# Earlier start of the first layer-0 output-projection tile: new buffers for that tile, and output-weight rounding moved to the Pool engine

A Trainium2 kernel in raw Bass, reviewed for correctness before it was run.

## The reference

~~~python
import jax, jax.numpy as jnp
from jax import lax
import numpy as np
D_MODEL = 1024
BATCH = 1
SEQ = 2048
DEPTH = 2
CTX_LEN = 256
GRID_W = 64
N_MIXERS = 2
HGRN_HEADS = 8
HGRN_HEAD_DIM = D_MODEL // HGRN_HEADS
HGRN_WIDTH = HGRN_HEADS * HGRN_HEAD_DIM
CHUNK = 64
POOL_WINDOWS = (2, 4, 8, 16)
POOL_WIDTH = D_MODEL
POOL_GROUPS = len(POOL_WINDOWS)
POOL_GROUP_DIM = POOL_WIDTH // POOL_GROUPS
N_HGRN_LAYERS = (DEPTH + 1) // 2
N_POOL_LAYERS = DEPTH // 2
EPS = 1e-6
kernel_name = 'hybrid_hgrn2_pool_prefix_dit'
def rmsnorm(x, w):
    xf = x.astype(jnp.float32)
    y = xf * lax.rsqrt(jnp.mean(xf * xf, axis=-1, keepdims=True) + EPS)
    return (y * w.astype(jnp.float32)).astype(x.dtype)
def _adaln(cond, w, b):
    mod = jax.nn.silu(cond) @ w + b
    return jnp.split(mod[:, None, :], 3, axis=-1)
def lower_bounds(logits):
    lg = jnp.concatenate([logits, jnp.zeros_like(logits[:1])], axis=0).astype(jnp.float32)
    p = jax.nn.softmax(lg, axis=0)
    return jnp.cumsum(p, axis=0)[: logits.shape[0]]
def _heads(a):
    b, t, _ = a.shape
    return a.reshape(b, t, HGRN_HEADS, HGRN_HEAD_DIM).transpose(0, 2, 1, 3)
def _chunk(a):
    b, h, t, d = a.shape
    return a.reshape(b, h, t // CHUNK, CHUNK, d)
def _inter_chunk_states(k_c, v_c, b_c, s0):
    b_last = b_c[:, :, :, -1]
    k_end = k_c * jnp.exp(b_last[:, :, :, None, :] - b_c)
    u = jnp.einsum('bhnck,bhncv->bhnkv', k_end, v_c)
    decay = jnp.exp(b_last)
    def step(s, inp):
        d_n, u_n = inp
        return d_n[..., None] * s + u_n, s
    s_final, s_prev = lax.scan(step, s0, (jnp.moveaxis(decay, 2, 0), jnp.moveaxis(u, 2, 0)))
    return jnp.moveaxis(s_prev, 0, 2), s_final
def gla_forward(q, k, v, log_f, s0):
    b, h, t, _ = q.shape
    q_c, k_c, v_c = _chunk(q), _chunk(k), _chunk(v)
    b_c = jnp.cumsum(_chunk(log_f), axis=3)
    s_prev, _ = _inter_chunk_states(k_c, v_c, b_c, s0)
    o_inter = jnp.einsum('bhnck,bhnkv->bhncv', q_c * jnp.exp(b_c), s_prev)
    b_mid = b_c[:, :, :, CHUNK // 2 - 1:CHUNK // 2]
    a = jnp.einsum('bhnck,bhnsk->bhncs', q_c * jnp.exp(b_c - b_mid), k_c * jnp.exp(b_mid - b_c))
    a = jnp.where(jnp.tril(jnp.ones((CHUNK, CHUNK), dtype=bool)), a, 0.0)
    o_intra = jnp.einsum('bhncs,bhnsv->bhncv', a, v_c)
    return (o_inter + o_intra).reshape(b, h, t, -1)
def gla_final_state(k, v, log_f, s0):
    k_c, v_c = _chunk(k), _chunk(v)
    b_c = jnp.cumsum(_chunk(log_f), axis=3)
    _, s_final = _inter_chunk_states(k_c, v_c, b_c, s0)
    return s_final
def _rev(a):
    return jnp.flip(a, axis=2)
def _hgrn2_gates(h, w_in, lb):
    f_f, f_b, i = jnp.split((h @ w_in[:, : 3 * HGRN_WIDTH]).astype(jnp.float32), 3, axis=-1)
    out = []
    for d, f_pre in enumerate((f_f, f_b)):
        f = lb[d] + (1.0 - lb[d]) * jax.nn.sigmoid(f_pre)
        out.append((_heads(1.0 - f), _heads(jnp.log(f))))
    return out[0], out[1], _heads(i)
def hgrn2_final_states(h, w_in, lb):
    (k_f, lf_f), (k_b, lf_b), v = _hgrn2_gates(h, w_in, lb)
    zeros = jnp.zeros(v.shape[:2] + (HGRN_HEAD_DIM, HGRN_HEAD_DIM), jnp.float32)
    s_f = gla_final_state(k_f, v, lf_f, zeros)
    s_b = gla_final_state(_rev(k_b), _rev(v), _rev(lf_b), zeros)
    return s_f, s_b
def hgrn2_mixer(h, w_in, lb, gnorm_w, w_out, s0_f, s0_b):
    bsz, t, _ = h.shape
    (k_f, lf_f), (k_b, lf_b), v = _hgrn2_gates(h, w_in, lb)
    q, z = jnp.split(h @ w_in[:, 3 * HGRN_WIDTH:], 2, axis=-1)
    q = _heads(jax.nn.silu(q).astype(jnp.float32)) * (HGRN_HEAD_DIM ** -0.5)
    o_f = gla_forward(q, k_f, v, lf_f, s0_f)
    o_b = _rev(gla_forward(_rev(q), _rev(k_b), _rev(v), _rev(lf_b), s0_b))
    o = (o_f + o_b).transpose(0, 2, 1, 3)
    o = rmsnorm(o, gnorm_w.reshape(HGRN_HEADS, HGRN_HEAD_DIM))
    o = o.reshape(bsz, t, HGRN_WIDTH).astype(h.dtype) * jax.nn.silu(z)
    return o @ w_out
def _centred_mean(u, w):
    length = u.shape[-2]
    csum = jnp.concatenate([jnp.zeros_like(u[..., :1, :]), jnp.cumsum(u, axis=-2)], axis=-2)
    t = jnp.arange(length)
    lo = jnp.clip(t - w // 2, 0, length)
    hi = jnp.clip(t - w // 2 + w, 0, length)
    s = jnp.take(csum, hi, axis=-2) - jnp.take(csum, lo, axis=-2)
    return s / (hi - lo).astype(u.dtype)[:, None]
def pool_mixer(h, rows, row_len, w_in, w_grp, scale, w_out):
    bsz, t, _ = h.shape
    u, z = jnp.split(h @ w_in, 2, axis=-1)
    ug = u.astype(jnp.float32).reshape(bsz, rows, row_len, POOL_GROUPS, POOL_GROUP_DIM)
    pooled = jnp.stack([_centred_mean(ug[..., g, :], w) for g, w in enumerate(POOL_WINDOWS)], axis=-2) - ug
    y = jnp.einsum('brwgi,gio->brwgo', pooled, w_grp).reshape(bsz, t, POOL_WIDTH) * scale
    return (y.astype(h.dtype) * jax.nn.silu(z)) @ w_out
def setup_inputs(seed: int = 0) -> dict:
    key = jax.random.key(seed)
    ks = jax.random.split(key, 18)
    d, e, g = D_MODEL, HGRN_WIDTH, POOL_GROUP_DIM
    n = jax.random.normal
    return {
        'x': n(ks[0], (BATCH, SEQ, d), jnp.float32),
        'c': n(ks[1], (BATCH, d), jnp.float32),
        'ctx': n(ks[2], (BATCH, CTX_LEN, d), jnp.float32),
        'c_ctx': n(ks[3], (d,), jnp.float32),
        'ada_w': n(ks[4], (DEPTH, d, 3 * d), jnp.float32) * (0.5 * d ** -0.5),
        'ada_b': n(ks[5], (DEPTH, 3 * d), jnp.float32) * 0.02,
        'norm_w': 1.0 + 0.05 * n(ks[6], (DEPTH, d), jnp.float32),
        'hgrn_w_in': n(ks[7], (N_HGRN_LAYERS, d, 5 * e), jnp.float32) * d ** -0.5,
        'hgrn_lb_logits': 0.1 * n(ks[8], (N_HGRN_LAYERS, 2, e), jnp.float32),
        'hgrn_gnorm_w': 1.0 + 0.05 * n(ks[9], (N_HGRN_LAYERS, e), jnp.float32),
        'hgrn_w_out': n(ks[10], (N_HGRN_LAYERS, e, d), jnp.float32) * e ** -0.5,
        'pool_w_in': n(ks[11], (N_POOL_LAYERS, d, 2 * POOL_WIDTH), jnp.float32) * d ** -0.5,
        'pool_w_grp': n(ks[12], (N_POOL_LAYERS, POOL_GROUPS, g, g), jnp.float32) * g ** -0.5,
        'pool_scale': 1.0 + 0.05 * n(ks[13], (N_POOL_LAYERS, POOL_WIDTH), jnp.float32),
        'pool_w_out': n(ks[14], (N_POOL_LAYERS, POOL_WIDTH, d), jnp.float32) * POOL_WIDTH ** -0.5,
        'final_norm_w': 1.0 + 0.05 * n(ks[15], (d,), jnp.float32),
    }
def reference(x, c, ctx, c_ctx, ada_w, ada_b, norm_w, hgrn_w_in, hgrn_lb_logits, hgrn_gnorm_w,
              hgrn_w_out, pool_w_in, pool_w_grp, pool_scale, pool_w_out, final_norm_w):
    rows = x.shape[1] // GRID_W
    lbs = lower_bounds(hgrn_lb_logits)
    h_ctx = ctx
    for i in range(DEPTH):
        is_hgrn = (i % N_MIXERS == 0)
        j = i // N_MIXERS
        ctx_update = any(l % N_MIXERS == 0 for l in range(i + 1, DEPTH))
        shift, scale, gate = _adaln(c, ada_w[i], ada_b[i])
        hx = rmsnorm(x, norm_w[i]) * (1.0 + scale) + shift
        if is_hgrn or ctx_update:
            c_shift, c_scale, c_gate = _adaln(c_ctx[None, :], ada_w[i], ada_b[i])
            hc = rmsnorm(h_ctx, norm_w[i]) * (1.0 + c_scale) + c_shift
        if is_hgrn:
            s_f, s_b = hgrn2_final_states(hc, hgrn_w_in[j], lbs[j])
            x = x + gate * hgrn2_mixer(hx, hgrn_w_in[j], lbs[j], hgrn_gnorm_w[j], hgrn_w_out[j], s_f, s_b)
            if ctx_update:
                zeros = jnp.zeros_like(s_f)
                h_ctx = h_ctx + c_gate * hgrn2_mixer(hc, hgrn_w_in[j], lbs[j], hgrn_gnorm_w[j], hgrn_w_out[j], zeros, zeros)
        else:
            x = x + gate * pool_mixer(hx, rows, GRID_W, pool_w_in[j], pool_w_grp[j], pool_scale[j], pool_w_out[j])
            if ctx_update:
                h_ctx = h_ctx + c_gate * pool_mixer(hc, 1, hc.shape[1], pool_w_in[j], pool_w_grp[j], pool_scale[j], pool_w_out[j])
    return rmsnorm(x, final_norm_w)
_drawn_inputs = setup_inputs
def setup_inputs(seed=0):
    import zlib
    import numpy as np
    out = dict(_drawn_inputs(seed))
    spreads = {}
    factors = {'ctx': 8.0,
     'c_ctx': 8.0,
     'norm_w': 3.191,
     'hgrn_lb_logits': 8.0,
     'hgrn_gnorm_w': 5.732,
     'pool_scale': 6.186}
    for name, (base, spread) in spreads.items():
        noise = np.random.default_rng([zlib.crc32(name.encode()), seed]).standard_normal(out[name].shape)
        drawn = base * np.exp(spread * noise) if base else spread * noise
        out[name] = __import__('jax').numpy.asarray(drawn.astype(out[name].dtype))
    for name, factor in factors.items():
        out[name] = (out[name] * factor).astype(out[name].dtype)
    return out
~~~

## The kernel before

This version passed the check below.

Parts that the change does not touch are left out, as marked.

~~~python
import concourse.bass as bass
from concourse import mybir
from contextlib import ExitStack
FP32 = mybir.dt.float32
FP32R = mybir.dt.float32r
BF16 = mybir.dt.bfloat16
U8 = mybir.dt.uint8
ALU = mybir.AluOpType
ACT = mybir.ActivationFunctionType
P = 128
D = 1024
KT = D // P
SEQ = 2048
CTX = 256
NCOL = CTX + SEQ
BLK = 512
NBLK = SEQ // BLK
HEADS = 8
CHUNK = 64
GRID_W = 64
WINDOWS = (2, 4, 8, 16)
EPS = 1e-6
CLAMP = 2.0 ** 60
R_ADAB, R_NORM, R_GN, R_LB, R_PS, R_C, R_CC, R_ALL = 0, 48, 64, 72, 88, 96, 104, 112
GROUPS = ([("v", "c")] + [("v", b) for b in range(NBLK)] + [("q", b) for b in range(NBLK)]
# ... lines 26 to 28 left out
NG = len(GROUPS)
SLICES = ["v", "q", "f", "b", "z"]
W_COL = {"f": 0, "b": 1, "v": 2, "q": 3, "z": 4}
NS = len(SLICES)
NHALF = 2 * NS
F0 = 9
X0 = 5
NV = 5
NX = NG - X0
NF = 10
NA = 8
LAST_OF = {k: max(i for i, g in enumerate(GROUPS) if g[0] == k) for k in SLICES}
assert NG == 23 and NX == 18
NLATE = 16
LCOL = 4 * D // NLATE
# ... lines 44 to 48 left out
LATE_ADD = 16
LATE_OUT = 18
# ... lines 51 to 56 left out
NCHAIN = chain_steps(NF - 1)
AHEAD = 14
def lat(fi):
    return None if fi in (0, 5) else (fi - 1 if fi < 5 else fi - 2)
CUTS = {0: [(0, 2), (0, 3)], 5: [(0, 4), (0, 5)], 9: [(0, 6), (0, 7)],
        14: [(0, 8), (0, 9)], 19: [(1, 0), (1, 1)]}
RING = 4
def hybrid_kernel(nc, x, ctx, ada_w, ada_late, vecs, w_in, w_out, pool_w_in, pool_w_grp, pool_w_out,
                  final_w, ident_in, mask_in, inv_in, out):
    x1_d = nc.dram_tensor("x1_scratch", (SEQ, D), FP32, kind="Internal").ap()
    gt_d = nc.dram_tensor("gated_scratch", (D, SEQ), FP32, kind="Internal").ap()
    gy_d = nc.dram_tensor("pooled_scratch", (D, SEQ), FP32, kind="Internal").ap()
    gate_d = nc.dram_tensor("gate_scratch", (32, P), FP32, kind="Internal").ap()
    es = ExitStack()
    with es:
# ... lines 72 to 87 left out
        def sem(name):
            return es.enter_context(nc.semaphore(name))
        bank = [es.enter_context(nc.psum_tensor(f"bank{i}", [P, BLK], FP32)) for i in range(8)]
        PJ0, PJ1, TB, AB, U0, U1, OB, MB = range(8)
        MROW = (U0, OB, MB, PJ1)
# ... lines 93 to 171 left out
        w_at = after_h1
        wo_hi0 = place("wo_hi0", [P, KT, D], FP32R)
        wo_lo0 = place("wo_lo0", [P, KT, D], BF16)
        gateb = place("gateb", [P, D], FP32)
        og_bf = place("og_bf", [P, 2, KT, P], BF16)
        xn = place("xn", [P, 2, D], FP32)
        hf1_at = cursor[0]
        hf1 = place("hf1", [P, 2, KT, P], FP32)
        og = place("og", [P, 2, KT, P], FP32)
        og_hi = place("og_hi", [P, 2, KT, P], FP32R)
        og_lo = place("og_lo", [P, 2, KT, P], FP32R)
        xr = place("xr", [P, 3, D], FP32)
        cursor[0] = held
        wo_raw0 = place("wo_raw0", [P, KT, NCOL], FP32)[:, :, CTX + 2 * BLK:CTX + 4 * BLK]
        cursor[0] = hf1_at
        fwb = place("fwb", [P, D], FP32)
        cursor[0] = held
        wo_raw1b = place("wo_raw1b", [P, 4, D], FP32)
        wo_hi1 = place("wo_hi1", [P, KT, D], FP32R)
        wo_lo1 = place("wo_lo1", [P, KT, D], BF16)
        assert cursor[0] <= after_h1
        cursor[0] = w_at
        wo_raw1a = place("wo_raw1a", [P, 4, D], FP32)
        wo_hi, wo_lo = (wo_hi0, wo_hi1), (wo_lo0, wo_lo1)
        def wo_raw(layer, k):
            if layer == 0:
                return wo_raw0[:, k, :]
            return wo_raw1a[:, k, :] if k < 4 else wo_raw1b[:, k - 4, :]
        def slot0(n):
            return hf1_at + (n + 1) * 2 * D * 4
# ... lines 202 to 220 left out
        dd = place("dd", [P, 2, 8, 80], FP32)
        def pw(which, m):
            a, b = {"hi": (pw_hi_a, pw_hi_b), "lo": (pw_lo_a, pw_lo_b), "bf": (pw_bf_a, pw_bf_b)}[which]
            return a[:, m, :, :] if m < 2 else b[:, m - 2, :, :]
# ... lines 225 to 247 left out
        NTL = SEQ // P
# ... lines 249 to 255 left out
        def tile_of(i):
            return 4 * (NBLK - 1 - i // 4) + i % 4
        def bf_ready(e, layer, i):
            if i == 0:
                e.wait_ge(s["obf0_ready"], layer + 1)
            else:
                e.wait_ge(s["obf_ready"], (NTL - 1) * layer + i)
        def load_gated(sp, layer, i):
            n, t = NTL * layer + i, tile_of(i)
            if i >= 2:
                sp.wait_ge(s["olo_ready"], n - 1)
                bf_ready(sp, layer, i - 2)
            if i % 4 == 0:
                b = t // 4
                if layer == 0:
                    sp.wait_ge(s[f"og_out{b}"], 16 * HEADS)
                else:
                    for par in range(2):
                        sp.wait_ge(s[f"gy_out{NBLK * par + b}"], 16 * 2 * 2)
            src = (gt_d, gy_d)[layer]
            sp.dma_start(og[:, i % 2, :, :],
                         src[:, t * P:(t + 1) * P].rearrange("(k p) n -> p k n", p=P)).then_inc(s[f"ot_in{i % 2}"], 16)
        def store_gy(sp, g):
            for n in range(2 * NBLK):
                sp.wait_ge(s["gy_ready"], 2 * NBLK * g + n + 1)
                row = g * 2 * P + (n // NBLK) * P
                b = NBLK - 1 - n % NBLK
                sp.dma_start(gy_d[row:row + P, b * BLK:(b + 1) * BLK],
                             py[:, g % 2, n // NBLK, b, :]).then_inc(s[f"gy_out{NBLK * (g % 2) + b}"], 16)
                if g == 3 and n == NBLK + 1:
                    sp.wait_ge(s["pw_cut"], 32)
                    load_gated(sp, 1, 0)
                    t = tile_of(0)
                    sp.wait_ge(s["p_ready"], 33)
# ... lines 290 to 327 left out
        def _(sp):
# ... lines 329 to 348 left out
            def head(h, first, last):
                for st in range(NG):
                    for dh, m in CUTS.get(st, []):
                        if not (dh and last):
                            load_half(h + dh, m)
                    if first and st == 0:
                        for t in range(8, NT0):
                            load_x0(sp, t)
                    for i in (late_index(st, first, False), late_index(st + 1, first, True)):
                        if i is not None:
                            load_late(h, i)
            heads(sp, head)
            sp.wait_ge(s["proj_done"], (HEADS - 1) * NG + 21)
            for j in range(4):
                sp.dma_start(wo_raw0[:, 2 * j:2 * j + 2, :],
                             w_out[2 * j * P:2 * (j + 1) * P, :].rearrange("(k p) n -> p k n", p=P)
                             ).then_inc(s[f"wo_in{j}"], 16)
            sp.wait_ge(s["x_done"], NX * HEADS)
            load_gated(sp, 0, 0)
            sp.wait_ge(s["o_done"], NA * HEADS)
            sp.wait_ge(s["og_mul"], NBLK * HEADS)
            sp.wait_ge(s["gate_out"], 16)
            sp.dma_start(gateb[:, :], gate_d[0:KT, :].rearrange("(a k) n -> a (k n)", a=1).to_broadcast([P, D])
                         ).then_inc(s["gate_in"], 16)
            for i in range(NTL):
                if i + 1 < NTL:
                    load_gated(sp, 0, i + 1)
                t = tile_of(i)
                if i >= 3:
# ... lines 378 to 381 left out
            def load_slices(g, ms):
                for m in ms:
# ... lines 384 to 388 left out
                    sp.dma_start(pw_raw[:, n % 2, :, :],
                                 pw_v[:, 4 * half:4 * half + 4, col:col + P]).then_inc(s[f"praw_in{n % 2}"], 16)
            sp.wait_ge(s["y_done"], NTL - 1)
            load_slices(0, range(2))
            sp.wait_ge(s["h1_ready"], 2 * NTL)
# ... lines 394 to 408 left out
            for j in range(2):
                sp.dma_start(wo_raw1a[:, 2 * j:2 * j + 2, :], w_out_v[:, 2 * j:2 * j + 2, :]).then_inc(s[f"wo_in{j}"], 16)
            store_gy(sp, 3)
            sp.wait_ge(s["proj_done"], HEADS * NG + 64)
            for j in range(2, 4):
                sp.dma_start(wo_raw1b[:, 2 * j - 4:2 * j - 2, :], w_out_v[:, 2 * j:2 * j + 2, :]
                             ).then_inc(s[f"wo_in{j}"], 16)
            sp.dma_start(gateb[:, :], gate_d[3 * KT:4 * KT, :].rearrange("(a k) n -> a (k n)", a=1).to_broadcast([P, D])
                         ).then_inc(s["gate_in"], 16)
# ... lines 418 to 432 left out
        def _(pool):
# ... lines 434 to 436 left out
            def cut_half(h, m):
# ... lines 438 to 445 left out
                pool.tensor_tensor(w_hi[:, b, :, :], raw, zero_col[:, 0:1].unsqueeze(2).to_broadcast([P, 4, P]),
                                   ALU.add).then_inc(s["w_part"], 1)
                pool.tensor_copy(w_bf[:, b, :, :], raw).then_inc(s["w_part"], 1)
                need(pool, "w_part", 2 * NHALF, h, 2 * m + 1)
                pool.tensor_tensor(w_lo[:, b, :, :], raw, w_hi[:, b, :, :].bitcast(FP32),
                                   ALU.subtract).then_inc(s["w_cut"], 1)
            for m in range(2):
                cut_half(0, m)
            def head(h, first, last):
                for st in range(NG):
# ... lines 456 to 471 left out
                    for dh, m in CUTS.get(st, []):
                        if not (dh and last):
                            cut_half(h + dh, m)
            heads(pool, head)
            def round_gated(layer):
                for i in range(1, NTL):
                    n = NTL * layer + i
                    pool.wait_ge(s[f"ot_in{i % 2}"], 16 * (n // 2 + 1))
                    if i >= 2:
                        pool.wait_ge(s["y_done"], n - 1)
                    if n == 1:
                        pool.wait_ge(s["og_ready"], NBLK * HEADS)
                    pool.tensor_copy(og_bf[:, i % 2, :, :], og[:, i % 2, :, :]).then_inc(s["obf_ready"], 1)
            round_gated(0)
            for n in range(32):
                m = n % 8
                pool.wait_ge(s[f"praw_in{n % 2}"], 16 * (n // 2 + 1))
                if n == 2:
                    pool.wait_ge(s["h1_ready"], 2 * NTL)
                    pool.wait_ge(s["x1_out0"], 16 * len(range(0, NTL, 3)))
                    pool.wait_ge(s["x1_out1"], 16 * len(range(1, NTL, 3)))
                    pool.wait_ge(s["x1_out2"], 16 * len(range(2, NTL, 3)))
                    pool.memset(upad[:, :, :, :], 0.0).then_inc(s["p_ready"], 1)
                if n >= 8:
                    pool.wait_ge(s["proj_done"], HEADS * NG + NBLK * (n // 2 - 4 + 1))
                raw = pw_raw[:, n % 2, :, :]
                pool.tensor_copy(pw("hi", m), raw).then_inc(s["pw_part"], 1)
                pool.tensor_copy(pw("bf", m), raw).then_inc(s["pw_part"], 1)
                pool.wait_ge(s["pw_part"], 2 * n + 1)
                pool.tensor_tensor(pw("lo", m), raw, pw("hi", m).bitcast(FP32),
                                   ALU.subtract).then_inc(s["pw_cut"], 1)
            pool.wait_ge(s["gy_ready"], 32)
            round_gated(1)
        @block.scalar
        def _(act):
# ... lines 507 to 516 left out
            for n in range(2 * KT):
                act.wait_ge(s[f"ada_in{n // 2}"], 16)
                if n >= 4:
                    act.wait_ge(s["mod_done"], n - 3)
                act.activation(ada_hi[:, n % 4, :], ada_sb[:, n // 2, n % 2, :], ACT.Copy).then_inc(s["ahi_ready"], 1)
            act.wait_ge(s["mrow_zero"], 1)
            act.wait_ge(s["mod_done"], 2 * KT)
# ... lines 524 to 531 left out
            def head(h, first, last):
                for st in range(NG):
# ... lines 534 to 537 left out
                    need(act, "proj_done", NG, h, st + 1)
                    pj = bank[PJ0 + st % 2]
                    if kind == "v":
                        need(act, "v_tr", NV, h, st)
                        act.activation(v_t[:, 0:w], pj[:, 0:w], ACT.Copy).then_inc(s["proj_read"], 1)
                    else:
                        xi = st - X0
                        p = xi % 2
                        need(act, "x_done", NX, h, xi - 1)
                        ex = act.activation(xa[:, p, 0:w], pj[:, 0:w], ACT.Exp, scale=-1.0)
                        if kind in "qz":
                            act.activation(xb[:, p, 0:w], pj[:, 0:w], ACT.Copy).then_inc(s["proj_read"], 1)
                        else:
                            ex.then_inc(s["proj_read"], 1)
                    fi = st - 1 - F0
                    if 0 <= fi < NF:
                        p = (fi + 4) % 2
                        fwd = fi < 5
                        n = 4 if fi in (0, 5) else 8
                        bc = xa[:, p, 0:n * CHUNK].rearrange("p (c t) -> p c t", t=CHUNK)
                        need(act, "scanned", NF, h, fi + 1)
                        mid = bc[:, :, CHUNK // 2 - 1] if fwd else bc[:, ::-1, CHUNK // 2]
                        act.activation(em[:, 0:n], mid, ACT.Exp).then_inc(s["small"], 1)
                        need(act, "centred", NF, h, fi + 1)
                        need(act, "small", NF, h, fi + 1)
                        act.activation(xa[:, p, 0:n * CHUNK], xb[:, p, 0:n * CHUNK], ACT.Exp).then_inc(s["e1_ready"], 1)
                        act.activation(kexp(p, n), xb[:, p, 0:n * CHUNK], ACT.Exp, scale=-1.0).then_inc(s["e_ready"], 1)
                    if X0 <= st < NG:
                        xi = st - X0
                        p = xi % 2
# ... lines 568 to 589 left out
                    if 0 <= fi < NF:
# ... lines 591 to 593 left out
                        act.activation(k_tok[:, fi % 2, 0:n, :],
                                       bank[TB][:, 0:n * P].rearrange("p (a b) -> p a b", b=P),
                                       ACT.Copy).then_inc(s["kt_ready"], 1)
                    if last and st == 21:
                        act.wait_ge(s["late_row"], 1)
                        act.dma_start(gate_d, grow[:, :]).then_inc(s["gate_out"], 16)
                    fi = st - (F0 + 4)
                    if 1 <= fi < 5:
                        b = GROUPS[F0 + fi][1]
                        need(act, "o_done", NA, h, fi)
                        need(act, f"og_out{b}", 16, h, 0)
                        act.activation(o_t[:, b, :], bank[OB][:, :], ACT.Copy).then_inc(s["o_read"], 1)
                    if st in (0, 2) and not first:
                        store_gated(act, h, -2 if st == 0 else -1)
# ... lines 608 to 610 left out
                    if 0 <= bi < NBLK:
                        b = NBLK - 1 - bi
                        need(act, "o_read", NA, h, 4 + bi + 1)
                        for j in range(4):
                            if j >= 2:
                                need(act, "sq_ready", 4 * NBLK, h, 4 * bi + j - 1)
                            act.activation(junkh[:, j % 2, :], o_t[:, b, j * P:(j + 1) * P], ACT.Square,
                                           accum_out=hss[:, j:j + 1]).then_inc(s["sq_ready"], 1)
                        need(act, "sq_ready", 4 * NBLK, h, 4 * (bi + 1))
                        need(act, "og_mul", NBLK, h, bi)
                        act.activation(hrs[:, :], hss[:, :], ACT.Ln, scale=1.0 / P, bias=eps[:, 0:1]
                                       ).then_inc(s["rs_ln"], 1)
                        need(act, "rs_ln", NBLK, h, bi + 1)
                        act.activation(hrs[:, :], hrs[:, :], ACT.Exp, scale=-0.5).then_inc(s["rs_ready"], 1)
            def store_gated(act, h, bi):
                b = (NBLK - 1 - bi) % NBLK
                need(act, "og_ready", NBLK, h, bi + 1)
                row = h * P - P if bi < 0 else h * P
                act.dma_start(gt_d[bass.ds(row, P), b * BLK:(b + 1) * BLK], o_t[:, b, :]
                              ).then_inc(s[f"og_out{b}"], 16)
            def kexp(p, n):
                return xb[:, p, 0:n * CHUNK]
            heads(act, head)
            store_gated(act, HEADS, -2)
            def round_tile(layer, i):
                n = NTL * layer + i
                act.wait_ge(s[f"ot_in{i % 2}"], 16 * (n // 2 + 1))
                if i >= 2:
                    act.wait_ge(s["y_done"], n - 1)
                act.activation(og_hi[:, i % 2, :, :], og[:, i % 2, :, :], ACT.Copy).then_inc(s["ohi_ready"], 1)
                if i == 0:
                    act.activation(og_bf[:, 0, :, :], og[:, 0, :, :], ACT.Copy).then_inc(s["obf0_ready"], 1)
            def round_weights(layer, ks):
                for k in ks:
                    act.wait_ge(s[f"wo_in{k // 2}"], 16 * (layer + 1))
                    act.activation(wo_hi[layer][:, k, :], wo_raw(layer, k), ACT.Copy).then_inc(s["wo_cut"], 1)
            act.wait_ge(s["o_done"], NA * HEADS)
            round_weights(0, range(3))
            round_tile(0, 0)
            round_weights(0, range(3, KT))
            store_gated(act, HEADS, -1)
            for i in range(NTL + 1):
                if i + 1 < NTL:
                    round_tile(0, i + 1)
                if i < NTL:
                    t = tile_of(i)
                    act.wait_ge(s["x1_ready"], i + 1)
                    act.dma_start(x1_d[t * P:(t + 1) * P, :], xr[:, i % 3, :]).then_inc(s[f"x1_out{i % 3}"], 16)
                    rms(act, xr[:, i % 3, :], xn[:, i % 2, :], 1, i)
                if i == 1:
                    act.wait_ge(s["set_dve"], 6)
                if i >= 1:
# ... lines 663 to 672 left out
            with act.Fori(0, 2) as pair:
                for par in range(2):
                    g = 2 * pair + par
                    for st in range(4 * NBLK):
                        sl = st // NBLK
                        act.wait_ge(s["proj_done"], HEADS * NG + g * 16 + st + 1)
                        pj = bank[PJ0 + st % 2]
                        if sl < 2:
                            n = st
                            ppool_free(act, g, n)
                            act.activation(upad[:, n % 2, :, 8:8 + GRID_W],
                                           pj[:, :].rearrange("p (r w) -> p r w", w=GRID_W),
                                           ACT.Copy).then_inc(s["proj_read"], 1)
                        else:
                            n = st - 8
                            gy_free(act, g, n)
                            act.activation(pxa[:, n % 2, :], pj[:, :], ACT.Exp, scale=-1.0)
                            act.activation(pxb[:, n % 2, :], pj[:, :], ACT.Copy).then_inc(s["proj_read"], 1)
                            act.wait_ge(s["pclamped"], g * 8 + n + 1)
                            act.activation(pxa[:, n % 2, :], pxa[:, n % 2, :], ACT.Ln, bias=1.0).then_inc(s["pln1p"], 1)
                            act.wait_ge(s["pln1p"], g * 8 + n + 1)
                            act.activation(pxa[:, n % 2, :], pxa[:, n % 2, :], ACT.Exp, scale=-1.0
                                           ).then_inc(s["psg_ready"], 1)
            act.wait_ge(s["proj_done"], HEADS * NG + 52)
            round_tile(1, 0)
            act.wait_ge(s["proj_done"], HEADS * NG + 64)
            round_weights(1, range(KT))
            act.wait_ge(s["gy_ready"], 32)
            for i in range(NTL):
                if i + 1 < NTL:
                    round_tile(1, i + 1)
                act.wait_ge(s["x1_ready"], NTL + i + 1)
                rms(act, xr[:, i % 3, :], xn[:, i % 2, :], 2, i)
        @block.vector
        def _(dve):
# ... lines 708 to 741 left out
            for n in range(2 * KT):
                dve.wait_ge(s["ahi_ready"], n + 1)
                dve.tensor_tensor(ada_lo[:, n % 4, :], ada_sb[:, n // 2, n % 2, :],
                                  ada_hi[:, n % 4, :].bitcast(FP32), ALU.subtract).then_inc(s["alo_ready"], 1)
            dve.wait_ge(s["mrow_zero"], 2)
            dve.wait_ge(s["mod_done"], 2 * KT)
            for i in range(2):
                dve.tensor_copy(mrow[0:4, 1, i * BLK:(i + 1) * BLK], bank[MROW[2 + i]][0:4, :]).then_inc(s["mrow_dve"], 1)
            dve.wait_ge(s["set_act"], 3)
            step(dve.tensor_tensor(lbt[:, 4, :], lbt[:, 2, :], lbt[:, 3, :], ALU.add))
# ... lines 752 to 783 left out
            def head(h, first, last):
# ... lines 785 to 787 left out
                for st in range(NG):
# ... lines 789 to 819 left out
                    if 0 <= fb < NF:
# ... lines 821 to 827 left out
                        dve.tensor_tensor(b3, a3, a3[:, :, mid:mid + 1].to_broadcast([P, nch, CHUNK]),
                                          ALU.subtract).then_inc(s["centred"], 1)
                    if X0 <= st < NG:
                        xi = st - X0
                        px = xi % 2
                        kind, blk = GROUPS[st]
                        w = width(blk)
                        need(dve, "proj_read", NG, h, st + 1)
                        dve.tensor_scalar(xa[:, px, 0:w], xa[:, px, 0:w], CLAMP, None, ALU.min
                                          ).then_inc(s["clamped"], 1)
                    if 0 <= fb < NF:
                        need(dve, "e_ready", NF, h, fb + 1)
                        last_t = CHUNK - 1 if fwd else 0
                        e1l = a3[:, :, last_t] if fwd else a3[:, ::-1, last_t]
                        dve.tensor_copy(ge[:, fb, 1:1 + nch], e1l).then_inc(s["gates_x"], 1)
                        if fb not in (4, 9):
                            dve.tensor_copy(ge[:, fb + 1, 0:1], e1l[:, nch - 1:nch]).then_inc(s["gates_x"], 1)
                        cnt = sum(1 if i in (4, 9) else 2 for i in range(fb + 1))
                        need(dve, "gates_x", 18, h, cnt)
                        a = 1 if fb in (0, 5) else 0
# ... lines 848 to 912 left out
            def late_piece(h, i):
                if i is None:
                    return
                k = i % KT
                need(dve, f"late_in{i % 2}", 8 * NLATE, h, 16 * (i // 2 + 1))
                if k == 0:
                    need(dve, "late_mm", 2, h, i // KT - 1)
                    dve.tensor_scalar(lacc[:, i // KT, :], ada1[i % 2][:, :], head_tab[:, k, 4:5], None, ALU.mult
                                      ).then_inc(s["late_acc"], 1)
                else:
                    need(dve, "late_acc", NLATE, h, i)
                    dve.scalar_tensor_tensor(lacc[:, i // KT, :], ada1[i % 2][:, :], head_tab[:, k, 4:5], lacc[:, i // KT, :],
                                             ALU.mult, ALU.add).then_inc(s["late_acc"], 1)
            def normalise_out(h, bi):
                b = (NBLK - 1 - bi) % NBLK
                need(dve, "rs_ready", NBLK, h, bi + 1)
                o = o_t[:, b, :].rearrange("p (a b) -> p a b", b=P)
                dve.tensor_tensor(o, o, hrs[:, :].unsqueeze(2).to_broadcast([P, 4, P]), ALU.mult
                                  ).then_inc(s["og_mul"], 1)
            def gate_out(h, bi):
                b = (NBLK - 1 - bi) % NBLK
                need(dve, "o_tr", NBLK, h, bi + 1)
                need(dve, "head_vec", 2, h, 0 if bi < 0 else 2)
                need(dve, "x_done", NX, h, NX - NBLK + bi + 1 if bi >= 0 else 0)
                dve.scalar_tensor_tensor(o_t[:, b, :], bank[MB][:, :], hg[:, 0:1], q_t[:, b, :],
                                         ALU.mult, ALU.mult).then_inc(s["og_ready"], 1)
            heads(dve, head)
            normalise_out(HEADS, -1)
            dve.wait_ge(s["late_sum"], HEADS + 1)
            step(dve.tensor_copy(gadd[:, 2, :], late[:, KT:2 * KT]))
            dve.scalar_tensor_tensor(gmul[:, 2, :], late[:, 2 * KT:3 * KT], 1.0, vcol[:, R_NORM + KT:R_NORM + 2 * KT],
                                     ALU.add, ALU.mult).then_inc(s["set_dve"], 1)
            def rest_weights(layer, ks):
                for k in ks:
                    dve.wait_ge(s["wo_cut"], KT * layer + k + 1)
                    dve.tensor_tensor(wo_lo[layer][:, k, :], wo_raw(layer, k),
                                      wo_hi[layer][:, k, :].bitcast(FP32), ALU.subtract).then_inc(s["wo_ready"], 1)
            def rest_tile(layer, i):
                n = NTL * layer + i
                dve.wait_ge(s["ohi_ready"], n + 1)
                dve.tensor_tensor(og_lo[:, i % 2, :, :], og[:, i % 2, :, :], og_hi[:, i % 2, :, :].bitcast(FP32),
                                  ALU.subtract).then_inc(s["olo_ready"], 1)
            def add_residual(layer, i):
                n = NTL * layer + i
                dve.wait_ge(s["y_done"], n + 1)
                for j in range(2):
                    y = bank[(PJ0 if i % 2 == 0 else OB) + j]
                    c = slice(j * BLK, (j + 1) * BLK)
                    dve.tensor_tensor(xn[:, i % 2, c], y[:, :], gateb[:, c], ALU.mult).then_inc(s["yg_ready"], 1)
                dve.wait_ge(s[f"xr_in{i % 3}"], 16 * (layer * len(range(i % 3, NTL, 3)) + i // 3 + 1))
                dve.wait_ge(s["yg_ready"], 2 * n + 2)
                dve.tensor_tensor(xr[:, i % 3, :], xr[:, i % 3, :], xn[:, i % 2, :], ALU.add).then_inc(s["x1_ready"], 1)
            rest_weights(0, range(3))
            rest_tile(0, 0)
            rest_weights(0, range(3, KT))
            gate_out(HEADS, -1)
            for b in range(NBLK):
                dve.wait_ge(s[f"og_out{b}"], 16 * HEADS)
            dve.wait_ge(s["gate_in"], 16)
            for i in range(NTL + 1):
                if i + 1 < NTL:
                    rest_tile(0, i + 1)
                if i < NTL:
                    if i >= 2:
                        dve.wait_ge(s["tr1_done"], 2 * (i - 1))
                    add_residual(0, i)
                    dve.wait_ge(s["nrm_act"], 3 * (NT0 + i + 1))
                    dve.tensor_scalar(xn[:, i % 2, :], xr[:, i % 3, :], rstd[:, 1, i:i + 1], None,
                                      ALU.mult).then_inc(s["xn_ready"], 1)
                if i >= 1:
                    n = i - 1
                    cols = slice(tile_of(n) * P, (tile_of(n) + 1) * P)
                    for j in range(2):
                        ks = slice(4 * j, 4 * j + 4)
# ... lines 987 to 989 left out
                        dve.tensor_tensor(h1_lo[:, ks, cols], hf1[:, n % 2, ks, :],
                                          h1_hi[:, ks, cols].bitcast(FP32), ALU.subtract).then_inc(s["h1_ready"], 1)
            dve.wait_ge(s["inv_in"], 16)
            pc = [0]
# ... lines 994 to 997 left out
            def pool_group(g, w):
                for st in range(4 * NBLK):
                    sl, b = st // NBLK, NBLK - 1 - st % NBLK
                    if sl < 2:
                        n = st
                        dve.wait_ge(s["proj_read"], HEADS * NG + 16 * g + st + 1)
                        cur = upad[:, n % 2, :, :]
                        size, i = 1, 0
# ... lines 1006 to 1020 left out
                    else:
                        n = st - 8
                        o = sl - 2
                        if n < NBLK:
                            for oo in range(2):
                                dve.wait_ge(s["y_mm"], 8 * g + 2 * n + 2)
                                dve.tensor_scalar(py[:, g % 2, oo, b, :], bank[U0 + oo][:, :],
                                                  vcol[:, R_PS + 2 * g + oo:R_PS + 2 * g + oo + 1], None,
                                                  ALU.mult).then_inc(s["y_read"], 1)
                        dve.wait_ge(s["proj_read"], HEADS * NG + 16 * g + st + 1)
                        dve.tensor_scalar(pxa[:, n % 2, :], pxa[:, n % 2, :], CLAMP, None, ALU.min
                                          ).then_inc(s["pclamped"], 1)
# ... lines 1033 to 1054 left out
        def _(pe):
            def wide_parts(out_ap, hi, lo, m_hi, start):
                pe.matmul(out_ap, hi, m_hi, start=start, stop=False)
                pe.matmul(out_ap, lo, m_hi, start=False, stop=False)
            def narrow_part(out_ap, bf, m_lo, stop):
                return pe.matmul(out_ap, bf, m_lo, start=False, stop=stop)
            pe.wait_ge(s["vec_in"], 16)
# ... lines 1062 to 1109 left out
            def project_narrow(h, st):
# ... lines 1111 to 1114 left out
                for k in range(KT):
                    b = (NHALF * h + 2 * sl + k // 4) % RING
                    last = narrow_part(pj, w_bf[:, b, k % 4, :], h_lo[:, k, col:col + w], k == KT - 1)
                last.then_inc(s["proj_done"], 1)
            def turn_out(h, bi):
                b = (NBLK - 1 - bi) % NBLK
                need(pe, "og_mul", NBLK, h, bi + 1)
# ... lines 1122 to 1125 left out
            def head(h, first, last_head):
                for st in range(NG):
# ... lines 1128 to 1162 left out
                    if 0 <= fi < NF and lat(fi) is not None:
# ... lines 1164 to 1177 left out
                        for j in range(4):
                            last = pe.matmul(o[:, j * P:(j + 1) * P], am[:, 2 * d + ai % 2, j, :],
                                             v_tok[:, 2 + 4 * b + j, :], start=False, stop=True,
                                             skip_group_check=True)
                        last.then_inc(s["o_done"], 1)
                    fi = st - (F0 + 3)
                    if 0 <= fi < NF:
# ... lines 1185 to 1206 left out
                    if st == 1 and not first:
                        turn_out(h, -1)
                    if last_head and st == LATE_OUT - 1:
                        pe.wait_ge(s["late_sum"], HEADS + 1)
                        pe.transpose(bank[MB][0:4 * KT, 0:P], late[:, :], ident[:, :]).then_inc(s["late_tr"], 1)
                    if st == F0 + 11:
                        if last_head:
                            pe.wait_ge(s["late_row"], 1)
                        else:
                            need(pe, "late_sum", 1, h, 2)
                    if st >= F0 + 11:
                        turn_out(h, st - (F0 + 11))
            heads(pe, head)
            turn_out(HEADS, -1)
            def out_proj(layer, i):
                n = NTL * layer + i
                pe.wait_ge(s["olo_ready"], n + 1)
                if n >= 2:
                    pe.wait_ge(s["yg_ready"], 2 * (n - 1))
                for k in range(KT):
                    if i == 0:
                        pe.wait_ge(s["wo_ready"], KT * layer + k + 1)
                    for j in range(2):
                        c = slice(j * BLK, (j + 1) * BLK)
                        wide_parts(bank[(PJ0 if i % 2 == 0 else OB) + j][:, :], og_hi[:, i % 2, k, :],
                                   og_lo[:, i % 2, k, :], wo_hi[layer][:, k, c], k == 0)
                bf_ready(pe, layer, i)
                for k in range(KT):
                    for j in range(2):
                        c = slice(j * BLK, (j + 1) * BLK)
                        last = narrow_part(bank[(PJ0 if i % 2 == 0 else OB) + j][:, :], og_bf[:, i % 2, k, :],
                                           wo_lo[layer][:, k, c], k == KT - 1)
                last.then_inc(s["y_done"], 1)
            for i in range(NTL + 1):
                if i < NTL:
                    out_proj(0, i)
                if i >= 1:
                    n = i - 1
                    pe.wait_ge(s["xn_ready"], n + 1)
                    for j in range(2):
                        if n >= 1:
                            pe.wait_ge(s["hf1_ready"], 2 * n - 1 + j)
                        for k in range(4):
                            last = pe.transpose(bank[TB + j][:, k * P:(k + 1) * P],
                                                xn[:, n % 2, (4 * j + k) * P:(4 * j + k + 1) * P], ident[:, :])
                        last.then_inc(s["tr1_done"], 1)
            pe.wait_ge(s["yg_ready"], 2 * NTL)
            with pe.Fori(0, 2) as pair:
                for par in range(2):
                    g = 2 * pair + par
                    for st in range(4 * NBLK + 1):
                        if st < 4 * NBLK:
# ... lines 1259 to 1261 left out
                            if par == 0 and st < NBLK:
                                pe.wait_ge(s["h1_ready"], 8 * (st + 1))
                            pe.wait_ge(s["proj_read"], HEADS * NG + g * 16 + max(st - 1, 0))
                            pj = bank[PJ0 + st % 2]
                            for k in range(KT):
# ... lines 1267 to 1269 left out
                            for k in range(KT):
                                m = 2 * sl + k // 4
                                last = narrow_part(pj[:, :], pw("bf", m)[:, k % 4, :],
                                                   h1_lo[:, k, b * BLK:(b + 1) * BLK], k == KT - 1)
                            last.then_inc(s["proj_done"], 1)
                        if 8 <= st < 12:
                            i = st - 8
# ... lines 1277 to 1290 left out
def kernel(**inputs):
# ... lines 1292 to 1323 left out
    for name, v in host:
        v = _np.ascontiguousarray(v)
        arrays[f"in_{name}"] = v
        args.append(nc.dram_tensor(f"in_{name}", v.shape, _mybir.dt.from_np(v.dtype), kind="ExternalInput").ap())
    args.append(nc.dram_tensor("out_0", (SEQ, D), FP32, kind="ExternalOutput").ap())
# ... lines 1329 to 1332 left out
~~~

## The change

The change starts the layer-0 output projection sooner. Tile 0 gets its own raw, high, low and bf16 buffers in columns of the layer-0 activations that the last head has finished with, so its load and split can run inside the last head's final stage. Pool takes over rounding `w_out` into `wo_hi0`. The TensorEngine runs `out_proj(0, 0)` before the last head's final output transpose, and waits for the weight residues only at the narrow product.

~~~diff
--- before.py
+++ after.py
@@ -182,8 +182,19 @@
         og_lo = place("og_lo", [P, 2, KT, P], FP32R)
         xr = place("xr", [P, 3, D], FP32)
         cursor[0] = held
         wo_raw0 = place("wo_raw0", [P, KT, NCOL], FP32)[:, :, CTX + 2 * BLK:CTX + 4 * BLK]
+        cursor[0] = held
+        first_hi = place("first_hi", [P, KT, NCOL], FP32R)
+        cursor[0] = held
+        first_raw = place("first_raw", [P, KT, NCOL], FP32)
+        first_bf = place("first_bf", [P, KT, NCOL], BF16)
+        og_first = {"raw": first_raw[:, :, 0:P], "hi": first_hi[:, :, P:2 * P],
+                    "lo": first_hi[:, :, CTX + BLK:CTX + BLK + P], "bf": first_bf[:, :, 0:P]}
+        def og_tile(which, layer, i):
+            if layer == 0 and i == 0:
+                return og_first[which]
+            return {"raw": og, "hi": og_hi, "lo": og_lo, "bf": og_bf}[which][:, i % 2, :, :]
         cursor[0] = hf1_at
         fwb = place("fwb", [P, D], FP32)
         cursor[0] = held
         wo_raw1b = place("wo_raw1b", [P, 4, D], FP32)
@@ -272,9 +283,9 @@
                 else:
                     for par in range(2):
                         sp.wait_ge(s[f"gy_out{NBLK * par + b}"], 16 * 2 * 2)
             src = (gt_d, gy_d)[layer]
-            sp.dma_start(og[:, i % 2, :, :],
+            sp.dma_start(og_tile("raw", layer, i),
                          src[:, t * P:(t + 1) * P].rearrange("(k p) n -> p k n", p=P)).then_inc(s[f"ot_in{i % 2}"], 16)
         def store_gy(sp, g):
             for n in range(2 * NBLK):
                 sp.wait_ge(s["gy_ready"], 2 * NBLK * g + n + 1)
@@ -362,10 +373,10 @@
             for j in range(4):
                 sp.dma_start(wo_raw0[:, 2 * j:2 * j + 2, :],
                              w_out[2 * j * P:2 * (j + 1) * P, :].rearrange("(k p) n -> p k n", p=P)
                              ).then_inc(s[f"wo_in{j}"], 16)
+            load_gated(sp, 0, 0)
             sp.wait_ge(s["x_done"], NX * HEADS)
-            load_gated(sp, 0, 0)
             sp.wait_ge(s["o_done"], NA * HEADS)
             sp.wait_ge(s["og_mul"], NBLK * HEADS)
             sp.wait_ge(s["gate_out"], 16)
             sp.dma_start(gateb[:, :], gate_d[0:KT, :].rearrange("(a k) n -> a (k n)", a=1).to_broadcast([P, D])
@@ -481,8 +492,12 @@
                         pool.wait_ge(s["y_done"], n - 1)
                     if n == 1:
                         pool.wait_ge(s["og_ready"], NBLK * HEADS)
                     pool.tensor_copy(og_bf[:, i % 2, :, :], og[:, i % 2, :, :]).then_inc(s["obf_ready"], 1)
+            pool.wait_ge(s["proj_done"], HEADS * NG)
+            for k in range(KT):
+                pool.wait_ge(s[f"wo_in{k // 2}"], 16)
+                pool.tensor_copy(wo_hi0[:, k, :], wo_raw0[:, k, :]).then_inc(s["wo_cut"], 1)
             round_gated(0)
             for n in range(32):
                 m = n % 8
                 pool.wait_ge(s[f"praw_in{n % 2}"], 16 * (n // 2 + 1))
@@ -548,8 +563,10 @@
                         if kind in "qz":
                             act.activation(xb[:, p, 0:w], pj[:, 0:w], ACT.Copy).then_inc(s["proj_read"], 1)
                         else:
                             ex.then_inc(s["proj_read"], 1)
+                    if last and st == NG - 1:
+                        round_tile(0, 0)
                     fi = st - 1 - F0
                     if 0 <= fi < NF:
                         p = (fi + 4) % 2
                         fwd = fi < 5
@@ -621,8 +638,14 @@
                         act.activation(hrs[:, :], hss[:, :], ACT.Ln, scale=1.0 / P, bias=eps[:, 0:1]
                                        ).then_inc(s["rs_ln"], 1)
                         need(act, "rs_ln", NBLK, h, bi + 1)
                         act.activation(hrs[:, :], hrs[:, :], ACT.Exp, scale=-0.5).then_inc(s["rs_ready"], 1)
+            def round_tile(layer, i):
+                n = NTL * layer + i
+                act.wait_ge(s[f"ot_in{i % 2}"], 16 * (n // 2 + 1))
+                if i >= 2:
+                    act.wait_ge(s["y_done"], n - 1)
+                act.activation(og_tile("hi", layer, i), og_tile("raw", layer, i), ACT.Copy).then_inc(s["ohi_ready"], 1)
             def store_gated(act, h, bi):
                 b = (NBLK - 1 - bi) % NBLK
                 need(act, "og_ready", NBLK, h, bi + 1)
                 row = h * P - P if bi < 0 else h * P
@@ -631,27 +654,17 @@
             def kexp(p, n):
                 return xb[:, p, 0:n * CHUNK]
             heads(act, head)
             store_gated(act, HEADS, -2)
-            def round_tile(layer, i):
-                n = NTL * layer + i
-                act.wait_ge(s[f"ot_in{i % 2}"], 16 * (n // 2 + 1))
-                if i >= 2:
-                    act.wait_ge(s["y_done"], n - 1)
-                act.activation(og_hi[:, i % 2, :, :], og[:, i % 2, :, :], ACT.Copy).then_inc(s["ohi_ready"], 1)
-                if i == 0:
-                    act.activation(og_bf[:, 0, :, :], og[:, 0, :, :], ACT.Copy).then_inc(s["obf0_ready"], 1)
             def round_weights(layer, ks):
                 for k in ks:
                     act.wait_ge(s[f"wo_in{k // 2}"], 16 * (layer + 1))
                     act.activation(wo_hi[layer][:, k, :], wo_raw(layer, k), ACT.Copy).then_inc(s["wo_cut"], 1)
-            act.wait_ge(s["o_done"], NA * HEADS)
-            round_weights(0, range(3))
-            round_tile(0, 0)
-            round_weights(0, range(3, KT))
+            act.activation(og_tile("bf", 0, 0), og_tile("raw", 0, 0), ACT.Copy).then_inc(s["obf0_ready"], 1)
+            round_tile(0, 1)
             store_gated(act, HEADS, -1)
             for i in range(NTL + 1):
-                if i + 1 < NTL:
+                if 0 < i < NTL - 1:
                     round_tile(0, i + 1)
                 if i < NTL:
                     t = tile_of(i)
                     act.wait_ge(s["x1_ready"], i + 1)
@@ -694,8 +707,9 @@
                             act.activation(pxa[:, n % 2, :], pxa[:, n % 2, :], ACT.Exp, scale=-1.0
                                            ).then_inc(s["psg_ready"], 1)
             act.wait_ge(s["proj_done"], HEADS * NG + 52)
             round_tile(1, 0)
+            act.activation(og_bf[:, 0, :, :], og[:, 0, :, :], ACT.Copy).then_inc(s["obf0_ready"], 1)
             act.wait_ge(s["proj_done"], HEADS * NG + 64)
             round_weights(1, range(KT))
             act.wait_ge(s["gy_ready"], 32)
             for i in range(NTL):
@@ -834,8 +848,10 @@
                         w = width(blk)
                         need(dve, "proj_read", NG, h, st + 1)
                         dve.tensor_scalar(xa[:, px, 0:w], xa[:, px, 0:w], CLAMP, None, ALU.min
                                           ).then_inc(s["clamped"], 1)
+                    if last and st == NG - 1:
+                        rest_tile(0, 0)
                     if 0 <= fb < NF:
                         need(dve, "e_ready", NF, h, fb + 1)
                         last_t = CHUNK - 1 if fwd else 0
                         e1l = a3[:, :, last_t] if fwd else a3[:, ::-1, last_t]
@@ -922,8 +938,13 @@
                 else:
                     need(dve, "late_acc", NLATE, h, i)
                     dve.scalar_tensor_tensor(lacc[:, i // KT, :], ada1[i % 2][:, :], head_tab[:, k, 4:5], lacc[:, i // KT, :],
                                              ALU.mult, ALU.add).then_inc(s["late_acc"], 1)
+            def rest_tile(layer, i):
+                n = NTL * layer + i
+                dve.wait_ge(s["ohi_ready"], n + 1)
+                dve.tensor_tensor(og_tile("lo", layer, i), og_tile("raw", layer, i), og_tile("hi", layer, i).bitcast(FP32),
+                                  ALU.subtract).then_inc(s["olo_ready"], 1)
             def normalise_out(h, bi):
                 b = (NBLK - 1 - bi) % NBLK
                 need(dve, "rs_ready", NBLK, h, bi + 1)
                 o = o_t[:, b, :].rearrange("p (a b) -> p a b", b=P)
@@ -946,13 +967,8 @@
                 for k in ks:
                     dve.wait_ge(s["wo_cut"], KT * layer + k + 1)
                     dve.tensor_tensor(wo_lo[layer][:, k, :], wo_raw(layer, k),
                                       wo_hi[layer][:, k, :].bitcast(FP32), ALU.subtract).then_inc(s["wo_ready"], 1)
-            def rest_tile(layer, i):
-                n = NTL * layer + i
-                dve.wait_ge(s["ohi_ready"], n + 1)
-                dve.tensor_tensor(og_lo[:, i % 2, :, :], og[:, i % 2, :, :], og_hi[:, i % 2, :, :].bitcast(FP32),
-                                  ALU.subtract).then_inc(s["olo_ready"], 1)
             def add_residual(layer, i):
                 n = NTL * layer + i
                 dve.wait_ge(s["y_done"], n + 1)
                 for j in range(2):
@@ -961,17 +977,16 @@
                     dve.tensor_tensor(xn[:, i % 2, c], y[:, :], gateb[:, c], ALU.mult).then_inc(s["yg_ready"], 1)
                 dve.wait_ge(s[f"xr_in{i % 3}"], 16 * (layer * len(range(i % 3, NTL, 3)) + i // 3 + 1))
                 dve.wait_ge(s["yg_ready"], 2 * n + 2)
                 dve.tensor_tensor(xr[:, i % 3, :], xr[:, i % 3, :], xn[:, i % 2, :], ALU.add).then_inc(s["x1_ready"], 1)
-            rest_weights(0, range(3))
-            rest_tile(0, 0)
-            rest_weights(0, range(3, KT))
+            rest_weights(0, range(KT))
+            rest_tile(0, 1)
             gate_out(HEADS, -1)
             for b in range(NBLK):
                 dve.wait_ge(s[f"og_out{b}"], 16 * HEADS)
             dve.wait_ge(s["gate_in"], 16)
             for i in range(NTL + 1):
-                if i + 1 < NTL:
+                if 0 < i < NTL - 1:
                     rest_tile(0, i + 1)
                 if i < NTL:
                     if i >= 2:
                         dve.wait_ge(s["tr1_done"], 2 * (i - 1))
@@ -1216,31 +1231,38 @@
                             need(pe, "late_sum", 1, h, 2)
                     if st >= F0 + 11:
                         turn_out(h, st - (F0 + 11))
             heads(pe, head)
-            turn_out(HEADS, -1)
             def out_proj(layer, i):
                 n = NTL * layer + i
                 pe.wait_ge(s["olo_ready"], n + 1)
+                if n == 0:
+                    pe.wait_ge(s["proj_read"], HEADS * NG)
+                if n == 1:
+                    pe.wait_ge(s["og_ready"], NBLK * HEADS)
                 if n >= 2:
                     pe.wait_ge(s["yg_ready"], 2 * (n - 1))
+                for k in range(KT):
+                    if i == 0:
+                        pe.wait_ge(s["wo_cut"], KT * layer + k + 1)
+                    for j in range(2):
+                        c = slice(j * BLK, (j + 1) * BLK)
+                        wide_parts(bank[(PJ0 if i % 2 == 0 else OB) + j][:, :], og_tile("hi", layer, i)[:, k, :],
+                                   og_tile("lo", layer, i)[:, k, :], wo_hi[layer][:, k, c], k == 0)
+                bf_ready(pe, layer, i)
                 for k in range(KT):
                     if i == 0:
                         pe.wait_ge(s["wo_ready"], KT * layer + k + 1)
                     for j in range(2):
                         c = slice(j * BLK, (j + 1) * BLK)
-                        wide_parts(bank[(PJ0 if i % 2 == 0 else OB) + j][:, :], og_hi[:, i % 2, k, :],
-                                   og_lo[:, i % 2, k, :], wo_hi[layer][:, k, c], k == 0)
-                bf_ready(pe, layer, i)
-                for k in range(KT):
-                    for j in range(2):
-                        c = slice(j * BLK, (j + 1) * BLK)
-                        last = narrow_part(bank[(PJ0 if i % 2 == 0 else OB) + j][:, :], og_bf[:, i % 2, k, :],
+                        last = narrow_part(bank[(PJ0 if i % 2 == 0 else OB) + j][:, :], og_tile("bf", layer, i)[:, k, :],
                                            wo_lo[layer][:, k, c], k == KT - 1)
                 last.then_inc(s["y_done"], 1)
             for i in range(NTL + 1):
                 if i < NTL:
                     out_proj(0, i)
+                    if i == 0:
+                        turn_out(HEADS, -1)
                 if i >= 1:
                     n = i - 1
                     pe.wait_ge(s["xn_ready"], n + 1)
                     for j in range(2):
~~~

## The check

The check is the build for the chip, then a run in the instruction-level simulator with its race detector on. The run must end, and the outputs must be finite and agree with the reference within bounds. The ways it can end:

A. it passes
B. a data race: two accesses to the same memory (SBUF, PSUM or DRAM) that nothing orders, a PSUM bank conflict among them
C. a semaphore race: a wait that different increments can meet, or an increment or clear that is not ordered with a wait and can change what the wait sees
D. deadlock or hang: instructions wait on each other for ever, whether the build finds the cycle, the simulator stops, or the run times out
E. NaN or inf turns up in an output or on the way
F. wrong values: finite, but they differ from the reference by more than the check allows
G. a read of memory that was never written or still holds another tile's data, or an access out of bounds
H. the build refuses the kernel: no space, an operand or instruction that the hardware rules do not allow, or a check of the builder such as low-precision accumulation
I. the chip stops the program with an error

## The review, before the run

The riskiest part is where the new buffers sit, because every one is an overlay.

**Overlays inside the h_hi area.**
- `raw` (columns 0:P) and `hi` (P:2P) are context columns, last projected at stage 14. SP has waited for `proj_done` at 21 of the last head, and ACT for 23. Safe.
- `lo` sits in block 1, last read at stage 21. DVE writes it at stage 22 after `need(dve, "proj_read", NG, h, st + 1)`. Safe.
- `wo_raw0` covers blocks 2 and 3, disjoint from all three.
- Later `h1` writes over these bytes follow `tr1_done`, hence the end of `out_proj(0, 0)`. Safe.

**`first_bf` against `wo_hi0`.** This place deserves the least trust.
- `first_bf` starts at held + 8·2304·4 = held + 73728, with rows of 4608 bytes. Its slices `[:, k, 0:P]` occupy 256 bytes each: k=5 at 96768, k=6 at 101376..101632, k=7 at 105984..106240, all relative to held.
- `wo_hi0` starts at `after_h1`. The h1 pair is `[P, KT, SEQ]` in 4-byte and bf16 form, 65536 + 32768 = 98304 bytes. The wo_raw1b/wo_hi1/wo_lo1 overlay from `held`, bounded by `after_h1`, suggests h1 starts at `held`.
- That puts `wo_hi0` at held + 98304..131072, so it covers k=6 and k=7 of `first_bf`: `wo_hi0[:, 0, 768:832]` and `wo_hi0[:, 1, 896:960]`.
- The placement lines are hidden, so the space budget is a second check. From `wo_hi0` to the end of `xr` is 32768+16384+4096+4096+8192+4·8192+12288 = 110592 bytes. The Trainium skill's SBUF page gives about 208 KiB usable, 212992 bytes. `after_h1` is then at most 102400, even with held at zero, below the end of the k=7 slice. Placing `wo_hi0` after the whole layer-0 h pair would not fit.

Ordering of the two writers:
- Pool writes `wo_hi0` after `pool.wait_ge(s["proj_done"], HEADS * NG)` and `wo_in`. That protects the projection's reads of the old data, but not the new bf16 tile.
- ACT writes `og_tile("bf", 0, 0)` after `store_gated(act, HEADS, -2)`, that is, after `og_ready`. It waits on no `wo_cut`, and Pool does not wait on `obf0_ready`.
- DVE also reads `wo_hi0` in `rest_weights`, and PE reads it in `wide_parts` before `bf_ready`. Neither is ordered against ACT's write.

This is an unordered write/write pair, with write/read pairs behind it. If it ran unflagged, either the weights or the bf16 tile would be corrupt.

**Deadlock.**
- ACT's `round_tile(0, 0)` at stage 22 needs the block-3 store of the last head. That store's stage is hidden. `turn_out` runs at stage 20+bi for bi=0 to 2 and at the next head's stage 1 for bi=3, and the bi=2 and bi=3 stores come one stage later (next head's 0 and 2), so bi=0 should be stored at 21, before the wait.
- SP issues the load after its heads and `proj_done` 21, with no dependence on ACT's stage 22.
- After the heads, `out_proj(0, 0)` needs `wo_cut`, `obf0_ready` and `wo_ready`. DVE supplies `wo_ready` before `gate_out(HEADS, -1)`, which alone needs the delayed `turn_out`. `rest_tile(0, 1)` needs ACT's tile 1 and SP's load, neither behind that transpose. No cycle.

**Counts.** `wo_cut` gets 8 from Pool, then 8 from ACT in layer 1. `obf0_ready` gets one per layer. `ohi_ready` and `olo_ready` cover tiles 0, 1, then 2..15 through `0 < i < NTL - 1`. All match.

**PSUM.** Tile 0 uses PJ0/PJ1 after all `proj_read`. Tile 1 uses OB/MB after `og_ready` reaches 32, which follows the last MB read. Safe.

**Other overlays.** `wo_lo0` writes follow `normalise_out(HEADS, -1)`, which implies the last `o_done`. `og_hi[:, 1]` and `og_lo[:, 1]` are now written before the last `gate_out`; their old occupants are hidden, a smaller doubt.

**Numerics.** Pool's `tensor_copy` into FP32R is already used for `pw("hi", m)`. The split is unchanged.

Chances: A 10%, B 77%, C 1%, D 4%, E 1%, F 4%, G 1%, H 2%, I 0%.
Forecast: B

## The result

The version failed with a data race.

~~~text
RaceCondition: Single-core race (core 0)
WRITE(first_bf_120) without proper synchronization with prior op READ(wo_hi0_107) which is PE instruction #6834, but this WRITE is only synchronized with PE instructions through #6830.
Prior Instruction I-19115 :  PE Matmult out=[dt.float32@bank1_set:[[512, 128], [1, 512]]] in=[dt.float32r@wo_hi0_107_set+512:[[8192, 128], [1, 512]], dt.float32r@first_hi_118_set+768:[[18432, 128], [1, 128]]] start_tensor_calc=False stop_tensor_calc=False tile_size=(128, 128) tile_position=(0, 0) 
Current Instruction I-5113 : ACT Activation out=[dt.bfloat16@first_bf_120_set:[[18432, 128], [2304, 8], [1, 128]]] in=[dt.float32@first_raw_119_set:[[18432, 128], [2304, 8], [1, 128]], 0, 1, 0] func=ActivationFunctionType.Copy  update:S[obf0_ready]++1
~~~

## The repair

A later version passed the same check. Against the failing version:

~~~diff
--- before.py
+++ after.py
@@ -181,21 +181,22 @@
         og_hi = place("og_hi", [P, 2, KT, P], FP32R)
         og_lo = place("og_lo", [P, 2, KT, P], FP32R)
         xr = place("xr", [P, 3, D], FP32)
         cursor[0] = held
         wo_raw0 = place("wo_raw0", [P, KT, NCOL], FP32)[:, :, CTX + 2 * BLK:CTX + 4 * BLK]
         cursor[0] = held
         first_hi = place("first_hi", [P, KT, NCOL], FP32R)
         cursor[0] = held
         first_raw = place("first_raw", [P, KT, NCOL], FP32)
-        first_bf = place("first_bf", [P, KT, NCOL], BF16)
+        cursor[0] = held
+        first_bf = place("first_bf", [P, KT, 2 * NCOL], BF16)
         og_first = {"raw": first_raw[:, :, 0:P], "hi": first_hi[:, :, P:2 * P],
-                    "lo": first_hi[:, :, CTX + BLK:CTX + BLK + P], "bf": first_bf[:, :, 0:P]}
+                    "lo": first_hi[:, :, CTX + BLK:CTX + BLK + P], "bf": first_bf[:, :, 2 * (CTX + BLK + P):2 * (CTX + BLK + P) + P]}
         def og_tile(which, layer, i):
             if layer == 0 and i == 0:
                 return og_first[which]
             return {"raw": og, "hi": og_hi, "lo": og_lo, "bf": og_bf}[which][:, i % 2, :, :]
         cursor[0] = hf1_at
         fwb = place("fwb", [P, D], FP32)
         cursor[0] = held
         wo_raw1b = place("wo_raw1b", [P, 4, D], FP32)
         wo_hi1 = place("wo_hi1", [P, KT, D], FP32R)
~~~

## Why

**The fault.** `first_bf` shares SBUF bytes with `wo_hi0`, and no wait orders the two uses. These lines cause it:

- `first_raw = place("first_raw", [P, KT, NCOL], FP32)` starts at `held` and takes 8·2304·4 = 73728 bytes per partition.
- `first_bf = place("first_bf", [P, KT, NCOL], BF16)` follows with no cursor reset. It starts at held + 73728 with rows of 4608 bytes, and `first_bf[:, :, 0:P]` takes 256 bytes of each row.
- `wo_hi0` is placed from `w_at = after_h1`. If h1 begins at `held` and takes 98304 bytes, the k=6 slice (held + 101376 to 101632) lies 3072 to 3328 bytes into `wo_hi0`. That is `wo_hi0[:, 0, 768:832]`. The k=7 slice falls in `wo_hi0[:, 1, 896:960]`.

**Reading the message.** Its offsets count elements.

- `first_hi_118_set+768` is column CTX+BLK of k=0, the `"lo"` tile.
- `wo_hi0_107_set+512` is k=0, columns 512 to 1023, so j=1. `bank1` agrees, being PJ1.
- The prior instruction is therefore the second matmul of `wide_parts` in `out_proj(0, 0)` at k=0, j=1. Its moving operand contains elements 768 to 831.
- The current instruction is ACT's `act.activation(og_tile("bf", 0, 0), ...)`, which increments `obf0_ready`.

**Order of events.** After the heads, PE waits for the first `wo_cut` and starts the wide products. ACT runs `store_gated(act, HEADS, -2)` and then writes the bf16 tile. ACT waits on nothing that follows those matmuls. PE's `bf_ready(pe, layer, i)` makes PE wait for ACT's write, but only after all the wide products. ACT is thus known to be behind PE only through #6830, while the read is #6834.

The tool stopped at this write-after-read. By the printed code, ACT's write is also unordered against Pool's write of `wo_hi0` and DVE's read of it in `rest_weights`.

**A wait could not have cured it.** `wo_hi0` is needed for all 16 tiles of layer 0. Writing the bf16 tile after tile 0's wide reads would spoil the weights for tiles 1 to 15. Writing it before Pool's rounding would let Pool destroy part of the bf16 tile. The two need separate bytes. No such variant was run.

**The repair.** All of its changed lines serve this cure.

- `cursor[0] = held` brings `first_bf` back to the start of the dead activations.
- `[P, KT, 2 * NCOL]` in bf16 gives it the same 9216-byte row pitch as `first_raw` and `first_hi`.
- The column 2·(CTX+BLK+P) = 1792 lies 3584 bytes into a row, at FP32 column 896, and the tile occupies columns 896 to 959.

That is clear of raw (0 to 127), hi (128 to 255), lo (768 to 895) and `wo_raw0` (1280 to 2303). The last slice ends at 7·9216 + 3840 = 68352, inside the 73728-byte area and short of `wo_hi0`. The new bytes lie in block 1, like `lo`. No wait was changed, and the later version passed, so the overlap itself is removed rather than the report silenced.

**Not settled.** The line that sets `after_h1` is not printed. The message fits held + 98304 but does not prove it exactly. How the checker numbers waits among PE instructions is not shown either, so the gap from #6830 to #6834 cannot be turned into an exact list.

## On a chip

The fault would do harm on a chip as well: bf16 data written into `wo_hi0` would spoil weights that later wide products use, or Pool's rounding would overwrite part of the bf16 tile, depending on timing. This rests on the overlap shown by the code and the tool message, and on the Trainium skill's page "Trainium Architecture — The Big Picture", which says that engines run independently and synchronise only through semaphores; no chip run is shown.

## The review in hindsight

The review was right, both in the letter and in the place. The deciding step was turning each placement into byte ranges: `first_bf` starts at held + 73728, its k=6 slice is at 101376 to 101632, and this covers `wo_hi0[:, 0, 768:832]`. The matmul named by the tool reads `wo_hi0` elements 512 to 1023 of k=0, which contain that range.

It backed the inferred base of `wo_hi0` with a space budget, so the conclusion did not hang on hidden lines alone. It then listed each engine that touches the bytes and asked what ACT waits for.

One difference is small. The review put the Pool/ACT write/write pair first and the reads "behind it", while the tool reported PE's read in `wide_parts` against ACT's write. The review had named that pair too, with the remark that it comes before `bf_ready`. It did not say that no wait could cure the overlap, since `wo_hi0` stays live for all 16 tiles.

## What to carry to other kernels

When a buffer is laid over dead memory by a cursor allocator, compute the byte range of every slice actually used and compare it with every other live overlay, including buffers placed from a different base. Two `place` calls in a row after one cursor reset stack up, so the second can run beyond the dead area or into bytes that another overlay already takes. If the other buffer is live while the new one still holds data to be read, as here, an extra wait is no cure, and the new buffer needs bytes apart from it.
